# A change to a kernel

A Trainium2 kernel in raw Bass. Each change is traced through the code before it is run; then its result is given, and at the end why.

## The inputs

From the reference program:

~~~python
D_MODEL = 1024
BATCH = 1
SEQ = 256
DEPTH = 2
CHUNK = 64
SUB_CHUNK = 16
POOL_WIDTH = 512
POOL_GROUPS = 4
POOL_WINDOWS = (2, 4, 8, 16)
POOL_GROUP_DIM = POOL_WIDTH // POOL_GROUPS
HGRN_HEADS = 4
HGRN_EXPAND = 128
HGRN_HEAD_DIM = 128
HGRN_FORGET = HGRN_HEADS * HGRN_EXPAND
HGRN_INPUT = HGRN_HEADS * HGRN_HEAD_DIM
N_BRANCHES = 2
D_IN = POOL_WIDTH + 2 * HGRN_FORGET + 2 * HGRN_INPUT + N_BRANCHES * D_MODEL
D_FF = 2816
EPS = 1e-6
MEM_LEN = 256
BLOCK_Q = 128
H_A = 8
DH_A = 64
DC_A = 128
H_IDX = 8
DH_IDX = 64
TOPK_MAX = 256
H_SB = 8
DH_SB = 64
C_CONV = 512
CONV_W = 3
W_A = H_A * DH_A
W_SB = H_SB * DH_SB
W_BRANCH = 512
N_BRANCH = 3
H_X = 4
DH_X = 128
N_BUCKETS = 32
MAX_DISTANCE = 128
DN_ALPHA = (2 * DEPTH) ** 0.25
DN_BETA = (8 * DEPTH) ** -0.25
LN_EPS = 1e-5
N_LN = 4
SPLITS = (W_A, DC_A, H_IDX * DH_IDX, DH_IDX, H_IDX, W_SB, W_SB, W_SB,
          C_CONV, C_CONV, C_CONV, D_MODEL, D_MODEL, D_MODEL)
P_TOTAL = sum(SPLITS)
_drawn_inputs = setup_inputs
def setup_inputs(seed=0):
    out = dict(first_inputs(seed))
    for name, value in second_inputs(seed + 1).items():
        if name != "x":
            out[name + "_2"] = value
    return out
def setup_inputs(seed=0):
    import zlib
    import numpy as np
    out = dict(_drawn_inputs(seed))
    spreads = {}
    factors = {'lb_logits': 3.286, 'b_gate_2': 8.0, 'kv_norm_g_2': 8.0, 'rel_bias_2': 8.0}
    for name, (base, spread) in spreads.items():
        noise = np.random.default_rng([zlib.crc32(name.encode()), seed]).standard_normal(out[name].shape)
        drawn = base * np.exp(spread * noise) if base else spread * noise
        out[name] = __import__('jax').numpy.asarray(drawn.astype(out[name].dtype))
    for name, factor in factors.items():
        out[name] = (out[name] * factor).astype(out[name].dtype)
    return out
~~~

## The kernel

This version passes the check below. Parts that the changes do not touch are left out, as marked.

~~~python
import numpy as np
from contextlib import ExitStack
import concourse.bass as bass
from concourse import mybir
F32 = mybir.dt.float32
F32R = mybir.dt.float32r
U32 = mybir.dt.uint32
ACT = mybir.ActivationFunctionType
ALU = mybir.AluOpType
AXX = mybir.AxisListType.X
P = 128
S = 256
D = 1024
KD = D // P
DFF = 2816
KF = DFF // P
LAYERS = 2
# ... lines 18 to 23 left out
LEVELS = (64, 32, 16, 8, 4, 2, 1)
# ... lines 25 to 115 left out
        self.eng, self.sem, self.n, self.turn = eng, sem, 0, 0
# ... lines 117 to 123 left out
        self.before, used = [], [0] * RING
# ... lines 125 to 127 left out
def program(nc, t):
# ... lines 129 to 134 left out
    subs = ["ffn", "mix1", "ffn"] * 2 + ["ffn", "mix2", "cross", "ffn"] * 2
    base = [0]
    for kinds in (FFN, MIX1, FFN) * 2 + (FFN, MIX2, CROSS, FFN) * 2:
        base.append(base[-1] + len(kinds))
    n_subs = len(subs)
    n_norms = n_subs + 1
    n_chunks = base[n_subs]
    with ExitStack() as ctx:
        def sb(name, shape, dt=F32):
            return ctx.enter_context(nc.sbuf_tensor(name, shape, dt))
        def sem(name):
            return ctx.enter_context(nc.semaphore(name))
# ... lines 147 to 152 left out
        with nc.sbuf_tensor("h_parts", [P, 2, KF, S], F32R) as h_parts:
            h_hi, h_lo = h_parts[:, 0], h_parts[:, 1]
        with nc.sbuf_tensor("branches", [P, 2, 12, S], F32R) as branches:
            br_hi, br_lo = branches[:, 0], branches[:, 1]
            with nc.sbuf_tensor("gates", [P, 20, S], F32) as gates:
                pass
            with nc.sbuf_tensor("merged", [P, 2, 8, S], F32R) as merged:
# ... lines 160 to 162 left out
        ident = sb("ident", [P, P])
        ones = sb("ones", [P, P])
        mean_col = sb("mean_col", [P, 1])
        mean_head = sb("mean_head", [P, 1])
        with nc.sbuf_tensor("levels", [P, len(LEVELS) + 1, P], F32) as levels:
            with nc.sbuf_tensor("pool_w", [P, 4 * P], F32) as pool_w:
                pass
        with nc.sbuf_tensor("small2", [P, 1508], F32) as small2:
            pass
        ctx.enter_context(nc.sbuf_tensor("small_place", [P, 1536], F32))
        counts = sb("counts", [P, 4, 16])
        norm_g = sb("norm_g", [P, 15 * KD])
        norm_b = sb("norm_b", [P, 15 * KD])
        small = sb("small", [P, 32])
        diag = sb("diag", [P, 2 * S])
        sm = sb("sm", [P, 128])
        cols1 = sb("cols1", [P, LAYERS, 3, HEADS1])
# ... lines 180 to 185 left out
        loaded = [sem(f"loaded{i}") for i in range(RING)]
        hi_done, lo_done, chunk_done = sem("hi_done"), sem("lo_done"), sem("chunk_done")
        acc_taken = [sem(f"acc_taken{i}") for i in range(RING)]
        x_loaded, consts_loaded, consts_set = sem("x_loaded"), sem("consts_loaded"), sem("consts_set")
        y_ready, sq_ready, stat_done, var_ready, sd_ready = (
# ... lines 191 to 197 stand in the diff
        out_stored, a_zeroed, pool_w_loaded, x_scaled = (
            sem(n) for n in ("out_stored", "a_zeroed", "pool_w_loaded", "x_scaled"))
        f_ln, k_exp, lb_ready = (sem(n) for n in ("f_ln", "k_exp", "lb_ready"))
        lb_exp, lb_logs = sem("lb_exp"), sem("lb_logs")
        la_d, la_ln, forget_ready = sem("la_d"), sem("la_ln"), sem("forget_ready")
        qog_tanh, qog_ready, v_ready = sem("qog_tanh"), sem("qog_ready"), sem("v_ready")
        u_ready, pooled_sum, pooled_ready, pool_mixed, pool_hi, pool_parts = (
            sem(n) for n in ("u_ready", "pooled_sum", "pooled_ready", "pool_mixed", "pool_hi", "pool_parts"))
        lev_d, lev_e, lev_q, lev_k, lev_done, lev_taken = (
            sem(n) for n in ("lev_d", "lev_e", "lev_q", "lev_k", "lev_done", "lev_taken"))
        gate_tanh, o_done, o_sq, o_stat, o_sd, o_diag, o_bc, ho_ready, ho_hi, ho_parts = (
            sem(n) for n in ("gate_tanh", "o_done", "o_sq", "o_stat", "o_sd", "o_diag", "o_bc", "ho_ready",
                             "ho_hi", "ho_parts"))
        o_var, o_copied, merged_ready, merged_hi, merged_parts = (
            sem(n) for n in ("o_var", "o_copied", "merged_ready", "merged_hi", "merged_parts"))
        names2 = ("small2_loaded rel_done rel_copied rel_loaded skew_stored bias_loaded iw_done iw_ready gate_bias "
# ... lines 214 to 219 left out
        e = {n: sem(n) for n in names2}
        names3 = "mem_loaded mem_hi mem_parts xl_done xmax_ready x_exp xp_ready xt_done xt_copied xo_done xo_hi xo_parts".split()
        e.update({n: sem(n) for n in names3})
        BIAS = tmp[:, 0:8]
# ... lines 224 to 232 left out
        SP = lambda n: gates[:, 12 + 2 * (n % 2):14 + 2 * (n % 2)].rearrange("p a b -> p (a b)")[:, 0:384]
# ... lines 234 to 242 left out
        MEM = [tmp[:, 20:22], tmp[:, 22:24], gates[:, 16:18], gates[:, 18:20]]
        skew = nc.dram_tensor("skew", (8, P * 384), F32, kind="Internal").ap()
        HOT = tmp[0:32, 40:42].rearrange("p a b -> p (a b)")[:, 0:384]
        REL = tmp[0:32, 12:16].rearrange("p a b -> p (a b)")
# ... lines 247 to 256 left out
        def flat(ap):
            return ap.rearrange("p a b -> p (a b)")
        def split_hi(act, c, slot, kind, turn=0, used=0):
            act.wait_ge(loaded[slot], 16 * (c // RING + 1) + turn * 16)
            if c >= RING:
                act.wait_ge(chunk_done, c - RING + 1 + used)
            n = kind * P
            nc.scalar.activation(w_hi[:, slot, 0:n], raw[:, slot, 0:n], ACT.Copy).then_inc(hi_done, 1)
        def split_lo(dve, c, slot, kind, turn=0, used=0):
            dve.wait_ge(hi_done, c + 1 + used)
            n = kind * P
            nc.vector.tensor_tensor(w_lo[:, slot, 0:n], raw[:, slot, 0:n], w_hi[:, slot, 0:n].bitcast(F32),
                                    ALU.subtract).then_inc(lo_done, 1)
# ... lines 270 to 272 left out
            def to(self, c):
                while self.next <= min(c, n_chunks - 1):
                    self.split(self.eng, self.next, self.next % RING, stream[self.next])
                    self.next += 1
        block = ctx.enter_context(nc.Block())
# ... lines 278 to 287 stand in the diff
                kind, k = stream[c], 1
                while c + k < n_chunks and stream[c + k] == kind:
                    k += 1
                w, at = t[f"w{kind}"], place[kind]
                def load(j, src, turn=0):
                    slot = (c + j) % RING
                    if c + j >= RING:
                        sp.wait_ge(lo_done, c + j - RING + 1 + RING * turn)
                    sp.dma_start(raw[:, slot, 0:kind * P], src).then_inc(loaded[slot], 16)
# ... lines 297 to 302 stand in the diff
                        for j in range(RING):
                            load(first + j, w[i * RING + (at + first + j)], i)
# ... lines 305 to 310 left out
            sp.wait_ge(x_new, KD * (n_norms - 6))
            sp.dma_start(t["out"], flat(x)).then_inc(out_stored, 16)
            sp.wait_ge(out_stored, 16)
        def y_event(N, n):
            if N == 0:
                return x_loaded, 16
            end = base[N]
            c = end - 2 * (KD - n) + 1 if subs[N - 1] == "ffn" else end - KD // 2 + n // 2
# ... lines 319 to 326 left out
        def _(pe):
# ... lines 328 to 338 left out
            def two_tiles(c, kt, src_hi, src_lo, used=0, turn=0, wait_k=None):
                chunk_ready(c, used, c, turn)
                slot = c % RING
                for tl in range(2):
                    for k in range(kt):
                        if tl == 0 and wait_k is not None:
                            wait_k(k)
                        last = mm3(acc[:, slot, tl * S:(tl + 1) * S], *wblock(slot, tl * kt + k),
                                   src_hi[:, k], src_lo[:, k], k == 0, k == kt - 1)
                last.then_inc(chunk_done, 1)
            def token_major(c):
                for half_ in range(2):
# ... lines 351 to 362 left out
                    last.then_inc(chunk_done, 1)
            def norm(N):
                for n in range(KD):
                    pe.wait_ge(sq_ready, KD * N + n + 1)
                    for tt in range(2):
                        if centred(N):
                            nc.tensor.matmul(stat[:, 2 * tt:2 * tt + 1], x[:, n, tt * P:(tt + 1) * P], mean_col[:, :],
                                             start=n == 0 and tt == 0, stop=n == 7, skip_group_check=True)
                        last = nc.tensor.matmul(stat[:, 2 * tt + 1:2 * tt + 2], SQ[:, n, tt * P:(tt + 1) * P],
# ... lines 372 to 380 stand in the diff
                    pe.wait_ge(x_parts, KD * s + k + 1)
                first = 0 if s else RING
                for j in range(first):
                    two_tiles(c0 + j, 8, x_hi, x_lo, wait_k=x_part if j == 0 else None)
                with pe.Fori(0, 5 - first // RING) as i:
                    for j in range(first, first + RING):
# ... lines 387 to 392 stand in the diff
                        c = c1 + j
# ... lines 394 to 401 left out
                        last.then_inc(chunk_done, 1)
            def mix1(s, l):
                c0 = base[s]
                def x_part(k):
                    pe.wait_ge(x_parts, KD * s + k + 1)
                for j in range(4):
                    two_tiles(c0 + j, 8, x_hi, x_lo, wait_k=x_part if j == 0 else None)
# ... lines 409 to 482 left out
            def bias_rows():
                pe.wait_ge(e["rel_loaded"], 32)
                for h in range(8):
                    if h >= 2:
                        pe.wait_ge(e["rel_copied"], h - 1)
                    nc.tensor.matmul(aux[:, h % 2, 0:384], REL[:, h * P:(h + 1) * P], HOT, start=True,
                                     stop=True).then_inc(e["rel_done"], 1)
            def mix2(s, l):
# ... lines 491 to 578 left out
                def arg(h):
# ... lines 580 to 584 left out
                    sp = SP(h)
# ... lines 586 to 651 left out
                    gate(n)
                    branch(n, (lambda k: pe.wait_ge(e["yb_parts"], 8 * l + 2 * k + 2)) if n == 8 else None)
# ... lines 654 to 663 stand in the diff
                            chunk_ready(c0 + 2, 0, c0 + 2 + tt)
                    chunk_ready(c0 + 2 + half_)
                    for tt in range(2):
                        for k in range(4):
                            kk = 4 * half_ + k
                            wh, wl = wblock((c0 + 2 + half_) % RING, k, 512)
                            out = acc[:, (c0 + 2 + tt) % RING, :]
                            nc.tensor.matmul(out, br_hi[:, kk, tt * P:(tt + 1) * P], wh, start=kk == 0, stop=False)
# ... lines 672 to 677 stand in the diff
                for q in range(6):
                    pe.wait_ge(acc_taken[(c0 + q) % RING], turns.before[c0 + q] + 1)
# ... lines 680 to 686 left out
                for n in range(4):
                    pe.wait_ge(e["xp_ready"], 4 * l + n + 1)
                    for q in range(4):
                        src = XL[:, 2 * n + q // 2, (q % 2) * P:(q % 2 + 1) * P]
                        last = nc.tensor.transpose(banks[n][:, q * P:(q + 1) * P], src, ident[:, :])
# ... lines 692 to 701 left out
                for j in range(4):
                    two_tiles(c0 + 6 + j, 4, br_hi[:, 8:12], br_lo[:, 8:12],
                              wait_k=(lambda k: pe.wait_ge(e["xo_parts"], 2 * l + k // 2 + 1)) if j == 0 else None)
            pe.wait_ge(consts_loaded, 16 * N_CONSTS)
# ... lines 706 to 713 stand in the diff
                    if subs[N] == "mix1":
                        mix1(N, subs[:N].count("mix1"))
                    if subs[N] == "mix2":
                        mix2(N, subs[:N].count("mix2"))
                    if subs[N] == "cross":
                        cross(N, subs[:N].count("cross"))
        @block.scalar
        def _(act):
            ac = Chain(act, a_chain)
            ahead = Ahead(act, split_hi)
            def square(N, n, turn=0, width=1, wait_turn=0):
                ev, val = y_event(N, n)
                act.wait_ge(ev, val + wait_turn)
# ... lines 727 to 732 stand in the diff
                for n in range(KD):
                    act.wait_ge(t_ready, KD * N + n + 1)
                    g = norm_g[:, KD * N + n:KD * N + n + 1]
                    if replaces(N):
                        nc.scalar.activation(x[:, n], T[:, n], ACT.Identity, scale=g,
                                             bias=norm_b[:, KD * N + n:KD * N + n + 1]).then_inc(x_new, 1)
                        if parts(N):
                            act.wait_ge(x_new, KD * (N - 6) + n + 1)
                            nc.scalar.activation(x_hi[:, n], x[:, n], ACT.Copy).then_inc(xh_ready, 1)
                    else:
                        nc.scalar.activation(x_hi[:, n], T[:, n], ACT.Copy, scale=g).then_inc(xh_ready, 1)
            def ffn(s, f):
                c0 = base[s]
                def pair(i, p, turn=0):
                    g = c0 + 2 * p
                    act.wait_ge(chunk_done, g + 1 + 4 * turn)
# ... lines 749 to 752 left out
                    nc.scalar.activation(h_hi[:, at], HID(p), ACT.Copy).then_inc(hid_hi, 1)
# ... lines 754 to 758 left out
                            split_hi(act, c + 4, c % RING, WIDE, turn=i, used=4 * i)
                ahead.next = c0 + 20
# ... lines 761 to 766 stand in the diff
                        square(s + 1, n, turn=2 * i, wait_turn=i)
                        for u in range(2):
# ... lines 769 to 779 stand in the diff
                    act.wait_ge(lb_ready, 2)
                    nc.scalar.activation(lbc[:, 8:10], lbc[:, 8:10], ACT.Ln).then_inc(lb_logs, 1)
                for p in range(2):
                    act.wait_ge(chunk_done, c0 + p + 1)
# ... lines 784 to 799 left out
                for p in range(2):
                    c = c0 + 2 + p
                    act.wait_ge(chunk_done, c + 1)
                    nc.scalar.activation(flat(QT[:, 2 * p:2 * p + 2]), acc[:, c % RING, :], ACT.Tanh, scale=0.5).then_inc(qog_tanh, 1)
                    ahead.to(c + 4)
                act.wait_ge(chunk_done, c0 + 5 + 1)
                for tt in range(2):
                    c = c0 + 4 + tt
                    nc.scalar.activation(flat(V[:, 2 * tt:2 * tt + 2]), acc[:, c % RING, :], ACT.Copy, scale=0.5).then_inc(acc_taken[c % RING], 1)
                ahead.to(c0 + 5 + 4)
                for p in range(2):
                    c = c0 + 6 + p
                    act.wait_ge(chunk_done, c + 1)
                    nc.scalar.activation(flat(U[:, 2 * p:2 * p + 2]), acc[:, c % RING, :], ACT.Copy).then_inc(acc_taken[c % RING], 1)
                    ahead.to(c + 4)
                for p in range(2):
                    c = c0 + 8 + p
                    act.wait_ge(chunk_done, c + 1)
                    nc.scalar.activation(flat(QT[:, 4 + 2 * p:6 + 2 * p]), acc[:, c % RING, :], ACT.Tanh, scale=0.5).then_inc(qog_tanh, 1)
                    ahead.to(c + 4)
                for g in range(4):
                    act.wait_ge(pool_mixed, 2 * l + g // 2 + 1)
                    nc.scalar.activation(br_hi[:, g], aux[:, g // 2, (g % 2) * S:(g % 2 + 1) * S], ACT.Copy,
                                         scale=cols1[:, l, 0, g:g + 1]).then_inc(pool_hi, 1)
# ... lines 824 to 830 left out
                for j in range(8):
# ... lines 832 to 834 left out
                    act.wait_ge(chunk_done, c + 1)
# ... lines 836 to 847 left out
                nc.scalar.activation(small[:, 16:24], small[:, 8:16], ACT.Sqrt).then_inc(o_sd, 1)
                ahead.to(c0 + 21 + 4)
                for p in range(2):
                    act.wait_ge(ho_ready, 2 * l + p + 1)
                    nc.scalar.activation(br_hi[:, 4 + 2 * p:6 + 2 * p], K[:, 2 * p:2 * p + 2], ACT.Copy).then_inc(ho_hi, 1)
                for j in range(4):
                    act.wait_ge(merged_ready, 4 * l + j + 1)
                    nc.scalar.activation(x_hi[:, 2 * j:2 * j + 2], T0[:, 2 * j:2 * j + 2], ACT.Copy, scale=0.5).then_inc(merged_hi, 1)
                    ahead.to(c0 + 22 + j + 4)
                for j in range(4):
# ... lines 858 to 873 stand in the diff
                ahead.to(c + 4)
            def mix2(s, l):
                c0 = base[s]
# ... lines 877 to 879 left out
                act.wait_ge(chunk_done, c + 1)
                ac(nc.scalar.activation(IK, acc[:, c % RING, 0:S], ACT.Copy))
                nc.scalar.activation(CKT, acc[:, c % RING, S:2 * S], ACT.Copy).then_inc(acc_taken[c % RING], 1)
# ... lines 883 to 888 left out
                nc.scalar.activation(CKS[:, 4:6], CKS[:, 2:4], ACT.Sqrt).then_inc(e["ck_sd"], 1)
# ... lines 890 to 897 left out
                nc.scalar.activation(CKF, aux[:, 0, 0:S], ACT.Copy).then_inc(e["ckf_ready"], 1)
# ... lines 899 to 904 left out
                for q in range(4):
                    act.wait_ge(e["lat_done"], 4 * l + q + 1)
                    h = 4 * (q // 2) + q % 2
                    nc.scalar.activation(QL[:, h:h + 3:2], aux[:, q % 2, :].rearrange("p (a b) -> p a b", a=2),
                                         ACT.Copy).then_inc(e["lat_ready"], 1)
# ... lines 910 to 912 left out
                nc.scalar.activation(br_hi[:, 8:10], CY, ACT.Copy).then_inc(e["conv_hi"], 1)
# ... lines 914 to 916 left out
                nc.scalar.activation(br_hi[:, 10:12], CY, ACT.Copy).then_inc(e["conv_hi"], 1)
# ... lines 918 to 955 left out
                for n in range(4):
# ... lines 957 to 959 left out
                    nc.scalar.activation(to, aux[:, g, :].rearrange("p (h t) -> p h t", h=4), ACT.Copy).then_inc(e["ol_ready"], 1)
                gate(1)
                for n in range(2):
                    act.wait_ge(e["ya_done"], 2 * l + n + 1)
                    nc.scalar.activation(br_hi[:, 2 * n:2 * n + 2].rearrange("p a b -> p (a b)"), aux[:, n, :], ACT.Copy).then_inc(e["ya_hi"], 1)
# ... lines 965 to 979 left out
                def heads_hi(h):
                    act.wait_ge(e["yb_done"], 8 * l + h + 1)
                    r = slice(64 * (h % 2), 64 * (h % 2) + 64)
                    nc.scalar.activation(br_hi[r, 4 + h // 2], (stat, bc)[h % 2][r, 0:S], ACT.Copy).then_inc(e["yb_hi"], 1)
# ... lines 984 to 997 left out
                for n in range(8, 12):
                    gate(n)
                    c = c0 + 18 + 2 * n
                    act.wait_ge(acc_taken[c % RING], turns.before[c] + 1)
# ... lines 1002 to 1015 stand in the diff
                for tt in range(2):
                    nc.scalar.activation(flat(XV[:, 2 * tt:2 * tt + 2]), acc[:, (c0 + 2 + tt) % RING, :], ACT.Copy)\
                        .then_inc(acc_taken[(c0 + 2 + tt) % RING], 1)
                ahead.to(c0 + 3 + 4)
                for j in range(2):
                    copy(c0 + 4 + j, XQ[:, 2 * j:2 * j + 2], float(P) ** -0.5)
                banks = [aux[:, 0, :], aux[:, 1, :], stat[:, :], bc[:, :]]
                for n in range(4):
                    act.wait_ge(e["xmax_ready"], 4 * l + n + 1)
                    for hh in range(2):
                        nc.scalar.activation(XL[:, 2 * n + hh], banks[n][:, hh * S:(hh + 1) * S], ACT.Exp,
                                             bias=MX[:, 2 * n + hh:2 * n + hh + 1],
                                             accum_out=SUM[:, 2 * n + hh:2 * n + hh + 1]).then_inc(e["x_exp"], 1)
                for n in range(4):
                    act.wait_ge(e["xt_done"], 4 * l + n + 1)
                    nc.scalar.activation(flat(XPT[:, 2 * n:2 * n + 2]), banks[n], ACT.Copy).then_inc(e["xt_copied"], 1)
# ... lines 1032 to 1048 stand in the diff
                    if subs[N] == "mix1":
                        mix1(N, subs[:N].count("mix1"))
                    if subs[N] == "mix2":
                        mix2(N, subs[:N].count("mix2"))
                    if subs[N] == "cross":
                        cross(N, subs[:N].count("cross"))
        @block.vector
        def _(dve):
# ... lines 1057 to 1059 left out
            def norm(N):
                dve.wait_ge(stat_done, N + 1)
                eps = EPS2 if centred(N) else EPS1
                if centred(N):
                    vc(V_.tensor_copy(small[:, 4:6], stat[:, 0:4:2]))
# ... lines 1065 to 1067 left out
                    V_.scalar_tensor_tensor(small[:, 0:2], stat[:, 1:4:2], eps, small[:, 6:8], ALU.add,
                                            ALU.subtract).then_inc(var_ready, 1)
                else:
                    V_.tensor_scalar(small[:, 0:2], stat[:, 1:4:2], eps, None, ALU.add).then_inc(var_ready, 1)
# ... lines 1072 to 1089 left out
                def lo(n):
                    if not parts(N):
                        return
                    dve.wait_ge(xh_ready, KD * N + n + 1)
# ... lines 1094 to 1103 left out
            def ffn(s, f):
                c0 = base[s]
                def pair(p, turn=0):
                    g = c0 + 2 * p
                    dve.wait_ge(acc_taken[g % RING], turns.before[g] + 1 + turn)
                    dve.wait_ge(chunk_done, g + 2 + 4 * turn)
# ... lines 1110 to 1127 left out
                def sum_tile(n, turn=0, tile=0):
                    b = c1 + 2 * n + 1
                    dve.wait_ge(chunk_done, b + 1 + 4 * turn)
# ... lines 1131 to 1144 left out
                for n in range(6, 8):
                    sum_tile(n)
# ... lines 1147 to 1152 stand in the diff
                    L = lambda j: lbc[:, j, :]
                    vc(V_.tensor_tensor(L(0), lo0, lo1, ALU.max))
                    vc.settle()
                    vc(V_.tensor_tensor(L(2), lo0, L(0), ALU.subtract))
                    V_.tensor_tensor(L(3), lo1, L(0), ALU.subtract).then_inc(lb_ready, 1)
# ... lines 1158 to 1167 left out
                    vc(V_.tensor_tensor(L(6), L(6), L(5), ALU.subtract))
# ... lines 1169 to 1175 left out
                for p in range(2):
# ... lines 1177 to 1179 left out
                    dve.wait_ge(chunk_done, c + 1)
# ... lines 1181 to 1312 left out
                V_.tensor_scalar(small[:, 8:16], stat[:, 0:8], EPS1, None, ALU.add).then_inc(o_var, 1)
# ... lines 1314 to 1317 left out
                V_.tensor_tensor(flat(QT[:, 4:8]).rearrange("p (a b) -> p a b", a=8),
                                 ident[:, None, :].to_broadcast([P, 8, P]),
                                 small[:, 8:16, None].to_broadcast([P, 8, P]), ALU.mult).then_inc(o_diag, 1)
# ... lines 1321 to 1326 left out
                for p in range(2):
                    dve.wait_ge(ho_hi, 2 * l + p + 1)
                    V_.tensor_tensor(br_lo[:, 4 + 2 * p:6 + 2 * p], K[:, 2 * p:2 * p + 2],
                                     br_hi[:, 4 + 2 * p:6 + 2 * p].bitcast(F32), ALU.subtract).then_inc(ho_parts, 1)
                for j in range(4):
                    c = c0 + 22 + j
                    t0, t1 = flat(T0[:, 2 * j:2 * j + 2]), flat(T1[:, 2 * j:2 * j + 2])
                    dve.wait_ge(chunk_done, c + 1)
# ... lines 1335 to 1339 left out
                    V_.scalar_tensor_tensor(flat(x_lo[:, 2 * j:2 * j + 2]), t0, 0.5, flat(x_hi[:, 2 * j:2 * j + 2]).bitcast(F32),
                                            ALU.mult, ALU.subtract).then_inc(merged_parts, 1)
                    ahead.to(c + 4)
                for j in range(4):
                    c = c0 + 26 + j
                    dve.wait_ge(chunk_done, c + 1)
# ... lines 1346 to 1354 stand in the diff
                    if j == 0:
# ... lines 1356 to 1361 stand in the diff
                for j in range(3):
                    ahead.to(c0 + j + 4)
# ... lines 1364 to 1392 left out
                def conv(p):
# ... lines 1394 to 1396 left out
                    dve.wait_ge(chunk_done, c + 2)
# ... lines 1398 to 1463 left out
                def branch(n):
# ... lines 1465 to 1477 left out
                    if n >= 8:
                        dve.wait_ge(acc_taken[c % RING], turns.before[c] + 1)
                        dve.wait_ge(e["mg_hi"], 4 * l + n - 7)
                        V_.scalar_tensor_tensor(flat(mg_lo[:, 2 * n - 16:2 * n - 14]), m, 0.5,
                                                flat(mg_hi[:, 2 * n - 16:2 * n - 14]).bitcast(F32), ALU.mult,
                                                ALU.subtract).then_inc(e["mg_parts"], 1)
# ... lines 1484 to 1487 left out
                for n in range(2):
                    dve.wait_ge(e["ya_hi"], 2 * l + n + 1)
                    V_.tensor_tensor(flat(br_lo[:, 2 * n:2 * n + 2]), aux[:, n, :], flat(br_hi[:, 2 * n:2 * n + 2]).bitcast(F32),
                                     ALU.subtract).then_inc(e["ya_parts"], 1)
# ... lines 1492 to 1495 left out
                def heads_lo(h):
                    dve.wait_ge(e["yb_hi"], 8 * l + h + 1)
                    r = slice(64 * (h % 2), 64 * (h % 2) + 64)
                    V_.tensor_tensor(br_lo[r, 4 + h // 2], (stat, bc)[h % 2][r, 0:S], br_hi[r, 4 + h // 2].bitcast(F32),
                                     ALU.subtract).then_inc(e["yb_parts"], 1)
# ... lines 1501 to 1512 left out
                    step(q)
# ... lines 1514 to 1526 stand in the diff
                for n in range(4):
                    dve.wait_ge(e["xl_done"], 4 * l + n + 1)
                    vc(V_.tensor_reduce(MX[:, 2 * n:2 * n + 2], banks[n][:, :].rearrange("p (h t) -> p h t", h=2), AXX, ALU.max))
                    vc.settle()
                    V_.tensor_scalar(MX[:, 2 * n:2 * n + 2], MX[:, 2 * n:2 * n + 2], -1.0, None, ALU.mult).then_inc(e["xmax_ready"], 1)
                for n in range(4):
                    dve.wait_ge(e["x_exp"], 8 * l + 2 * n + 2)
                    vc(V_.reciprocal(RIN[:, 2 * n:2 * n + 2], SUM[:, 2 * n:2 * n + 2]))
                    vc.settle()
                    V_.tensor_tensor(XL[:, 2 * n:2 * n + 2], XL[:, 2 * n:2 * n + 2],
                                     RIN[:, 2 * n:2 * n + 2, None].to_broadcast([P, 2, S]), ALU.mult).then_inc(e["xp_ready"], 1)
                for p in range(2):
# ... lines 1539 to 1555 stand in the diff
                    if subs[N] == "mix1":
                        mix1(N, subs[:N].count("mix1"))
                    if subs[N] == "mix2":
                        mix2(N, subs[:N].count("mix2"))
                    if subs[N] == "cross":
                        cross(N, subs[:N].count("cross"))
        @block.gpsimd
        def _(pool):
            gc = Chain(pool, g_chain)
            G_ = nc.gpsimd
            def mix1(s, l):
                c0 = base[s]
                pool.wait_ge(x_parts, KD * (s + 1))
# ... lines 1569 to 1589 left out
            def load_small(l, s):
                pool.wait_ge(x_parts, KD * (s + 1))
                pool.dma_start(small2[:, :], t["small2"][l]).then_inc(e["small2_loaded"], 16)
            def scale_x(s):
                pool.wait_ge(x_parts, KD * (s + 1))
                if subs[s] == "mix2":
                    pool.wait_ge(e["iw_done"], subs[:s].count("mix2") + 1)
                G_.tensor_scalar(x[:, :, :], x[:, :, :], ALPHA, 0.0, ALU.mult, ALU.add).then_inc(x_scaled, 1)
            def mix2(s, l):
# ... lines 1599 to 1602 left out
                G_.affine_select(out=SC[:, P:384], in_=SC[:, P:384], pattern=[[-1, S]], compare_op=ALU.is_ge,
                                 fill=HIDDEN, base=P, channel_multiplier=1).then_inc(e["score_masked"], 1)
                pool.wait_ge(e["pen_ready"], l + 1)
                gc(G_.affine_select(out=PEN[:, 0:P], in_=PEN[:, 0:P], pattern=[[-1, P]], compare_op=ALU.is_ge,
                                    fill=-1e30, base=0, channel_multiplier=1))
                G_.affine_select(out=PEN[:, P:384], in_=PEN[:, P:384], pattern=[[-1, S]], compare_op=ALU.is_ge,
                                 fill=-1e30, base=P, channel_multiplier=1).then_inc(e["pen_masked"], 1)
                def strict(v, done):
                    for q, a in enumerate((0, S)):
                        ins = G_.affine_select(out=v[:, a:a + P], in_=v[:, a:a + P], pattern=[[1, P]],
                                               compare_op=ALU.is_gt, fill=0.0, base=0, channel_multiplier=-1)
# ... lines 1614 to 1617 left out
                for h in range(8):
# ... lines 1619 to 1621 left out
                    if h < 7:
                        pool.wait_ge(e["sp_ready"], 8 * l + h + 2)
# ... lines 1624 to 1639 stand in the diff
                if subs[N] == "mix2":
                    mix2(N, subs[:N].count("mix2"))
                if subs[N] == "cross":
                    cross(N, subs[:N].count("cross"))
# ... lines 1644 to 1650 stand in the diff
    packed = pack(i)
    a = {f"w{k}": v for k, v in packed.items()}
    a["x"] = np.ascontiguousarray(i["x"][0].T.reshape(KD, P, S).transpose(1, 0, 2)).reshape(P, -1)
# ... lines 1654 to 1656 left out
    gains.append(i["final_norm"])
    for l in range(LAYERS):
        gains += [i["ln_g_2"][l, n] for n in range(4)]
    a["norm_g"] = columns(np.stack(gains))
    bias = [np.zeros(D, np.float32)] * 7 + [i["ln_b_2"][l, n] for l in range(LAYERS) for n in range(4)]
    a["norm_b"] = columns(np.stack(bias))
    a["cols1"] = columns(np.stack([i["pool_scale"], i["hgrn_norm"], i["lb_logits"]], 1))
    a["pool_w"] = np.ascontiguousarray(i["pool_w"].transpose(0, 2, 1, 3)).reshape(LAYERS, P, 4 * P)
    a.update(constants())
    a["mem"] = np.ascontiguousarray(i["mem_2"][0].T.reshape(KD, P, S).transpose(1, 0, 2)).reshape(P, -1)
# ... lines 1667 to 1683 left out
~~~

## The check

Each version is built for the chip and then run in the instruction-level simulator with its race detector on. The run must end, and the outputs must be finite and agree with the reference within bounds. A version can fail by a data race, a semaphore race, a deadlock, NaN or inf, wrong values, a read of memory that it has not written, or a refusal by the build. The simulator fills memory that was never written with NaN and refuses most reads of bytes that still belong to an earlier tile.

## Change 1, to the kernel above

~~~diff
--- before.py
+++ after.py
@@ -191,7 +191,7 @@
             sem(n) for n in ("y_ready", "sq_ready", "stat_done", "var_ready", "sd_ready"))
         diag_ready, bc_done, t_ready, xh_ready, x_parts = (
             sem(n) for n in ("diag_ready", "bc_done", "t_ready", "xh_ready", "x_parts"))
-        x_new = sem("x_new")
+        x_new, mixer_loaded, table_chosen = sem("x_new"), sem("mixer_loaded"), sem("table_chosen")
         silu_ready, hid_ready, hid_hi, hid_parts = (
             sem(n) for n in ("silu_ready", "hid_ready", "hid_hi", "hid_parts"))
         v_chain, a_chain, g_chain, p_chain = (sem(n) for n in ("v_chain", "a_chain", "g_chain", "p_chain"))
@@ -278,10 +278,8 @@
         @block.sync
         def _(sp):
             sp.dma_start(flat(x), t["x"]).then_inc(x_loaded, 16)
-            for name, to in (("ident", ident), ("levels", levels), ("counts", counts), ("norm_g", norm_g),
-                             ("norm_b", norm_b), ("cols1", cols1)):
-                n = "p a b -> p (a b)" if len(to.shape) == 3 else "p a b c -> p (a b c)"
-                sp.dma_start(to[:] if len(to.shape) == 2 else to[:].rearrange(n), t[name]).then_inc(consts_loaded, 16)
+            sp.dma_start(ident[:, :], t["ident"]).then_inc(consts_loaded, 16)
+            sp.dma_start(norm_g[:, :], t["norm_g"]).then_inc(consts_loaded, 16)
             place = {WIDE: 0, DOWN: 0, HALF: 0}
             c = 0
             while c < n_chunks:
@@ -297,6 +295,11 @@
                 first = RING if c == 0 else 0
                 for j in range(first):
                     load(j, w[at + j])
+                if c == 0:
+                    sp.dma_start(flat(levels), t["levels"]).then_inc(mixer_loaded, 16)
+                    sp.dma_start(flat(counts), t["counts"]).then_inc(mixer_loaded, 16)
+                    sp.dma_start(cols1[:].rearrange("p a b c -> p (a b c)"), t["cols1"]).then_inc(mixer_loaded, 16)
+                    sp.dma_start(norm_b[:, :], t["norm_b"]).then_inc(mixer_loaded, 16)
                 rounds = (k - first) // RING
                 if rounds > 1:
                     with sp.Fori(0, rounds) as i:
@@ -372,9 +375,15 @@
                                                 mean_col[:, :], start=n == 0 and tt == 0 and not centred(N),
                                                 stop=n == 7, skip_group_check=True)
                 last.then_inc(stat_done, 1)
+                is_cross = N < n_subs and subs[N] == "cross"
+                if is_cross:
+                    memory_keys(N, subs[:N].count("cross"), 0)
                 width = 2 * S if centred(N) else S
                 pe.wait_ge(diag_ready, N + 1)
                 nc.tensor.matmul(bc[:, 0:width], ones[:, :], diag[:, 0:width], start=True, stop=True).then_inc(bc_done, 1)
+                if is_cross:
+                    memory_keys(N, subs[:N].count("cross"), 1)
+                    memory_values(N)
             def ffn(s, f):
                 c0 = base[s]
                 def x_part(k):
@@ -387,6 +396,8 @@
                         two_tiles(c0 + j, 8, x_hi, x_lo, used=4 * i, turn=i, wait_k=x_part if j == 0 else None)
                 for j in range(20, 22):
                     two_tiles(c0 + j, 8, x_hi, x_lo)
+                if s == 6:
+                    bias_rows()
                 c1 = c0 + UP_CHUNKS
                 with pe.Fori(0, 4) as i:
                     for j in range(4):
@@ -654,10 +665,11 @@
                 for j in range(4):
                     two_tiles(c0 + 41 + j, 8, mg_hi, mg_lo,
                               wait_k=(lambda k: pe.wait_ge(e["mg_parts"], 4 * l + k // 2 + 1)) if j == 0 else None)
-            def cross(s, l):
+            def memory_keys(s, l, j):
+                two_tiles(base[s] + j, 8, br_hi, br_lo,
+                          wait_k=(lambda k: pe.wait_ge(e["mem_parts"], 4 * l + k // 2 + 1)) if j == 0 else None)
+            def memory_values(s):
                 c0 = base[s]
-                for j in range(2):
-                    two_tiles(c0 + j, 8, br_hi, br_lo, wait_k=(lambda k: pe.wait_ge(e["mem_parts"], 4 * l + k // 2 + 1)) if j == 0 else None)
                 for half_ in range(2):
                     for tt in range(2):
                         if half_ == 0:
@@ -672,6 +684,8 @@
                             nc.tensor.matmul(out, br_lo[:, kk, tt * P:(tt + 1) * P], wh, start=False, stop=False)
                             last = nc.tensor.matmul(out, br_hi[:, kk, tt * P:(tt + 1) * P], wl, start=False, stop=kk == 7)
                     last.then_inc(chunk_done, 1)
+            def cross(s, l):
+                c0 = base[s]
                 for j in range(2):
                     two_tiles(c0 + 4 + j, 8, x_hi, x_lo,
                               wait_k=(lambda k: pe.wait_ge(x_parts, KD * s + k + 1)) if j == 0 else None)
@@ -706,8 +720,6 @@
             pe.wait_ge(consts_set, 3)
             for N in range(n_norms):
                 norm(N)
-                if N == 6:
-                    bias_rows()
                 if N < n_subs:
                     if subs[N] == "ffn":
                         ffn(N, subs[:N].count("ffn"))
@@ -727,6 +739,12 @@
                 nc.scalar.activation(SQ[:, n:n + width] if isinstance(turn, int) else SQ[:, bass.ds(n + turn, 1)],
                                      x[:, n:n + width] if isinstance(turn, int) else x[:, bass.ds(n + turn, 1)],
                                      ACT.Square).then_inc(sq_ready, width)
+            def choose_sqrt():
+                if choices:
+                    act.wait_ge(table_chosen, len(choices))
+                choices.append(1)
+                nc.scalar.activation(small[:, 31:32], mean_col[:, :], ACT.Sqrt).then_inc(table_chosen, 1)
+            choices = []
             def norm(N):
                 act.wait_ge(var_ready, N + 1)
                 nc.scalar.activation(small[:, 2:4], small[:, 0:2], ACT.Sqrt).then_inc(sd_ready, 1)
@@ -761,6 +779,9 @@
                 for p in range(8, 11):
                     for u in pair(0, p):
                         ahead.to(c0 + 2 * p + u + 4)
+                if s == 6:
+                    bias_rows()
+                choose_sqrt()
                 c1 = c0 + UP_CHUNKS
                 with act.Fori(0, 3) as i:
                     for n in range(2):
@@ -769,11 +790,16 @@
                             c = c1 + 2 * n + u
                             split_hi(act, c + 4, c % RING, DOWN, turn=i, used=4 * i)
                 ahead.next = c1 + 16
+                if s == 6:
+                    act.wait_ge(e["skew_stored"], 16)
+                    act.dma_start(BIAS, skew[:, P:P + P * 383].rearrange("h (p w) -> p h w", w=383)[:, :, 0:S])\
+                        .then_inc(e["bias_loaded"], 16)
                 for n in range(6, 8):
                     square(s + 1, n)
                     ahead.to(c1 + 2 * n + 1 + 4)
             def mix1(s, l):
                 c0 = base[s]
+                act.wait_ge(mixer_loaded, 16 * N_MIXER)
                 if l:
                     act.wait_ge(lb_ready, 1)
                     nc.scalar.activation(lbc[:, 2:4], lbc[:, 2:4], ACT.Exp).then_inc(lb_exp, 1)
@@ -858,16 +884,11 @@
                     square(s + 1, 2 * j, width=2)
                     ahead.to(c0 + 26 + j + 4)
             def bias_rows():
-                act.wait_ge(x_parts, KD * 6 + 1)
-                act.dma_start(HOT, t["onehot"]).then_inc(e["rel_loaded"], 16)
-                act.dma_start(REL, t["rel"]).then_inc(e["rel_loaded"], 16)
                 for h in range(8):
                     act.wait_ge(e["rel_done"], h + 1)
                     nc.scalar.activation(STAGE[:, h * 384:(h + 1) * 384], aux[:, h % 2, 0:384], ACT.Copy).then_inc(e["rel_copied"], 1)
                 act.wait_ge(e["rel_copied"], 8)
                 act.dma_start(skew.rearrange("h (p w) -> p h w", p=P), STAGE.rearrange("p (h w) -> p h w", h=8)).then_inc(e["skew_stored"], 16)
-                act.wait_ge(e["skew_stored"], 16)
-                act.dma_start(BIAS, skew[:, P:P + P * 383].rearrange("h (p w) -> p h w", w=383)[:, :, 0:S]).then_inc(e["bias_loaded"], 16)
             def copy(c, to, scale=1.0):
                 act.wait_ge(chunk_done, c + 1)
                 nc.scalar.activation(flat(to), acc[:, c % RING, :], ACT.Copy, scale=scale).then_inc(acc_taken[c % RING], 1)
@@ -1002,14 +1023,15 @@
                     nc.scalar.activation(mg_hi[:, 2 * n - 16:2 * n - 14], MG[:, 2 * n - 16:2 * n - 14], ACT.Copy,
                                          scale=0.5).then_inc(e["mg_hi"], 1)
                     branch(n)
+                choose_sqrt()
+                act.wait_ge(chunk_done, c0 + 40 + 1)
+                act.wait_ge(e["mem_loaded"], 32 * (l + 1))
                 for j in range(4):
+                    nc.scalar.activation(br_hi[:, 2 * j:2 * j + 2], MEM[j], ACT.Copy).then_inc(e["mem_hi"], 1)
                     square(s + 1, 2 * j, width=2)
                     ahead.to(c0 + 41 + j + 4)
             def cross(s, l):
                 c0 = base[s]
-                for q in range(4):
-                    act.wait_ge(e["mem_loaded"], 32 * (l + 1))
-                    nc.scalar.activation(br_hi[:, 2 * q:2 * q + 2], MEM[q], ACT.Copy).then_inc(e["mem_hi"], 1)
                 for j in range(2):
                     copy(c0 + j, XK[:, 2 * j:2 * j + 2])
                 act.wait_ge(chunk_done, c0 + 4)
@@ -1032,17 +1054,19 @@
                 for p in range(2):
                     act.wait_ge(e["xo_done"], 2 * l + p + 1)
                     nc.scalar.activation(flat(br_hi[:, 8 + 2 * p:10 + 2 * p]), aux[:, p, :], ACT.Copy).then_inc(e["xo_hi"], 1)
+                choose_sqrt()
                 for j in range(4):
                     square(s + 1, 2 * j, width=2)
                     ahead.to(c0 + 6 + j + 4)
-            ahead.to(3)
-            act.wait_ge(consts_loaded, 16 * N_CONSTS)
             for n in range(KD):
                 square(0, n)
+            act.wait_ge(consts_set, 3)
+            choose_sqrt()
+            act.wait_ge(consts_loaded, 16 * N_CONSTS)
             for N in range(n_norms):
                 norm(N)
-                if N == 6:
-                    bias_rows()
+                if N == 0:
+                    ahead.to(3)
                 if N < n_subs:
                     if subs[N] == "ffn":
                         ffn(N, subs[:N].count("ffn"))
@@ -1147,6 +1171,7 @@
                     ahead.to(c1 + 2 * n + 1 + 4)
             def mix1(s, l):
                 c0 = base[s]
+                dve.wait_ge(mixer_loaded, 16 * N_MIXER)
                 hg = lambda h: cols1[:, l, 1, h:h + 1]
                 if l:
                     lo0, lo1 = cols1[:, 0, 2, :], cols1[:, 1, 2, :]
@@ -1346,9 +1371,7 @@
                     xt = flat(x[:, 2 * j:2 * j + 2])
                     V_.tensor_tensor(xt, xt, acc[:, c % RING, :], ALU.add).then_inc(acc_taken[c % RING], 1)
                     ahead.to(c + 4)
-            def bias_rows():
-                pass
-            def add_out(s, c0, n_out):
+            def add_out(s, c0, memory=None):
                 for j in range(4):
                     c = c0 + j
                     dve.wait_ge(chunk_done, c + 1)
@@ -1356,6 +1379,10 @@
                         dve.wait_ge(x_scaled, s - 5)
                     xt = flat(x[:, 2 * j:2 * j + 2])
                     V_.tensor_tensor(xt, xt, acc[:, c % RING, :], ALU.add).then_inc(acc_taken[c % RING], 1)
+                    if memory is not None:
+                        dve.wait_ge(e["mem_hi"], 4 * memory + j + 1)
+                        V_.tensor_tensor(br_lo[:, 2 * j:2 * j + 2], MEM[j], br_hi[:, 2 * j:2 * j + 2].bitcast(F32),
+                                         ALU.subtract).then_inc(e["mem_parts"], 1)
                     ahead.to(c + 4)
             def mix2(s, l):
                 c0 = base[s]
@@ -1514,13 +1541,9 @@
                 for n in range(8, 12):
                     gate(n)
                     branch(n)
-                add_out(s, c0 + 41, s + 1)
+                add_out(s, c0 + 41, l)
             def cross(s, l):
                 c0 = base[s]
-                for q in range(4):
-                    dve.wait_ge(e["mem_hi"], 4 * l + q + 1)
-                    V_.tensor_tensor(br_lo[:, 2 * q:2 * q + 2], MEM[q], br_hi[:, 2 * q:2 * q + 2].bitcast(F32),
-                                     ALU.subtract).then_inc(e["mem_parts"], 1)
                 for j in range(6):
                     ahead.to(c0 + j + 4)
                 banks = [aux[:, 0, :], aux[:, 1, :], stat[:, :], bc[:, :]]
@@ -1539,17 +1562,16 @@
                     dve.wait_ge(e["xo_hi"], 2 * l + p + 1)
                     V_.tensor_tensor(flat(br_lo[:, 8 + 2 * p:10 + 2 * p]), aux[:, p, :],
                                      flat(br_hi[:, 8 + 2 * p:10 + 2 * p]).bitcast(F32), ALU.subtract).then_inc(e["xo_parts"], 1)
-                add_out(s, c0 + 6, s + 1)
-            dve.wait_ge(consts_loaded, 16 * N_CONSTS)
+                add_out(s, c0 + 6)
             V_.memset(ones[:, :], 1.0).then_inc(consts_set, 1)
             V_.memset(mean_col[:, :], 1.0 / D).then_inc(consts_set, 1)
             V_.memset(mean_head[:, :], 1.0 / P).then_inc(consts_set, 1)
-            ahead.to(3)
             dve.wait_ge(consts_set, 3)
+            dve.wait_ge(consts_loaded, 16 * N_CONSTS)
             for N in range(n_norms):
                 norm(N)
-                if N == 6:
-                    bias_rows()
+                if N == 0:
+                    ahead.to(3)
                 if N < n_subs:
                     if subs[N] == "ffn":
                         ffn(N, subs[:N].count("ffn"))
@@ -1624,16 +1646,19 @@
                         strict(SP(h + 1), e["sp_masked"])
                     pool.wait_ge(e["a_exp"], 8 * l + h + 1)
                     strict(AW(h), e["a_masked"])
-            def cross(s, l):
                 pool.wait_ge(e["yb_parts"], 8 * (l + 1))
                 for half_, to in enumerate((tmp[:, 20:24], gates[:, 16:20])):
                     src = t["mem"][:, half_ * 4 * S:(half_ + 1) * 4 * S].rearrange("p (a b) -> p a b", a=4)
                     pool.dma_start(to, src).then_inc(e["mem_loaded"], 16)
+            def cross(s, l):
                 scale_x(s)
                 if l == 0:
                     load_small(1, s)
             for N in range(n_norms - 1):
                 if N == 6:
+                    pool.wait_ge(x_parts, KD * 6 + 1)
+                    pool.dma_start(HOT, t["onehot"]).then_inc(e["rel_loaded"], 16)
+                    pool.dma_start(REL, t["rel"]).then_inc(e["rel_loaded"], 16)
                     load_small(0, 6)
                 if subs[N] == "mix1":
                     mix1(N, subs[:N].count("mix1"))
@@ -1644,7 +1669,8 @@
                 if subs[N] == "ffn" and N >= 6:
                     scale_x(N)
 UNITS = [(7, 0), (7, 1)] + [(li, hp) for li in (0, 1, 2, 3, 4, 5, 6, 8) for hp in range(2)]
-N_CONSTS = 6
+N_CONSTS = 2
+N_MIXER = 4
 HIDDEN, TAKEN = -3.0e38, -3.3e38
 def host(i):
     i = {k: np.asarray(v) for k, v in i.items()}
~~~

### Trace

1. The hunks, in order.
 - Two new semaphores: `mixer_loaded`, `table_chosen`.
 - SP: `ident` and `norm_g` stay on `consts_loaded`. `levels`, `counts`, `cols1`, `norm_b` go on `mixer_loaded`, after the first RING weight loads.
 - PE: `memory_keys` and `memory_values` move into `norm` of a cross, around the `bc` matmul. `bias_rows` moves into ffn(6), after the up chunks.
 - ACT: `choose_sqrt` writes `small[:, 31:32]`. `bias_rows` moves to after the pairs, and the BIAS load follows the down Fori. mix1 waits on `mixer_loaded`. The memory copies to `br_hi` move to the end of mix2. `ahead.to(3)` follows norm(0).
 - DVE: mix1 waits on `mixer_loaded`, `add_out` makes the memory `br_lo`, and the start is reordered.
 - Pool: it loads HOT and REL. The memory DMA moves from the head of cross to the tail of mix2.
 - `N_CONSTS` becomes 2 and `N_MIXER` 4.

2. Constants. Two DMAs give `consts_loaded` 32, and PE, ACT and DVE wait for 16*2 = 32. Four DMAs give `mixer_loaded` 64, and ACT and DVE wait for 64. Both waits are for the full total, so no partial DMA count can satisfy them; the Trainium skill's "DMA: Bandwidth & Descriptors" says only the full increment means landed data. Is `norm_b` read early? It is read where `replaces(N)` holds. The x_new index `KD * (N - 6)` makes N = 6 the first, which comes after ACT's mix1(1) wait. `cols1` is read on ACT and DVE behind their new waits. Does PE or Pool read `levels` or `counts` with no wait? Those mix1 lines are left out. The PE data they work with comes from DVE or ACT semaphores after the wait, as far as names such as `forget_ready` show.

3. Start-up. ACT squares x after `x_loaded`, waits `consts_set` 3, then reads `mean_col`. DVE's three memsets give 3 before its own waits, so there is no circular wait. PE norm(0) waits for the constants and `sq_ready`; both arrive without any split. ACT and DVE split chunks 0..3 after norm(0). PE's ffn(0) chunk 0 waits for them, and nothing in norm(0) needs a chunk. The ffn Fori splits `c + 4`, so chunks 0..3 must precede it, and they do.

4. `choose_sqrt`. The first call has no wait, and call k waits for `table_chosen` k-1, raised by the preceding call. No call stands inside a Fori, so Python's count equals the run-time count. The printed columns of `small` in use are 0:8, 8:16 and 16:24; column 31 appears in no other printed line. The operands are SBUF fp32 and the input is positive (1/1024), which is legal and finite.

5. Memory copies against readers of `br_hi`. The last branch chunk, n = 11, is c0+18+22 = c0+40. ACT waits `chunk_done, c0 + 40 + 1`, so PE has finished index 40. Chunks 41..44 read `mg_hi` and `mg_lo`. Does `merged` overlap `branches`? It is allocated while `branches` is open, so it lies elsewhere. `merged` takes 16 tiles, the same start as `gates`, hence gates 0:16; MEM uses gates 16:20. The overwrite is ordered and disjoint.

6. The loop at the end of mix2, for a cycle. Trip j = 0: ACT raises `mem_hi` to 4l+1, then square waits for DVE's add of pair 0. DVE waits for chunk 41, adds, raises `acc_taken`, then waits `mem_hi` 4l+1, already raised. Trip 1 has the same shape, and trip 3 needs `mem_hi` 4l+4, raised before square 6. ACT splits chunks 45..48, and chunk 48 needs chunk 44 done. PE needs `mg_parts`, `lo_done` and the free slots for chunks 41..44, all from work before this loop. No cycle.

7. The cross norm. base[cross] = c0+45, so mix2's splits 45..48 are exactly cross chunks 0..3. Their PSUM slots were those of 41..44, released by `add_out`. `memory_keys(0)` waits for the slot, `lo_done` and `mem_parts`, all from work before the norm. It uses `acc`, not `stat` or `bc`, while DVE reads `stat`. Keys 1 and the values fill the remaining three slots. PE reaches chunk 4 only after x_parts and ACT's `copy` frees slot 0; ACT's copy follows its own norm, whose `bc_done` PE gives before keys 1. No circular wait.

8. Lost ordering: `mem_parts` used to follow DVE's norm, so ACT's write of XK used to follow DVE's last reads. Could XK now overwrite T under DVE? In a cross norm `replaces` is true, so ACT reads T itself in earlier instructions, after `t_ready`. The printed lower-part scheme there waits on `xh_ready`, but its operands are partly left out. MEM itself is consumed before `mem_parts`, which the keys await. MEM cannot share with SQ or T either, since formerly it stayed live through the norm.

9. Memory DMA. Pool formerly issued it at the head of `cross`, directly after mix2 and behind `yb_parts` 8(l+1). It now has the same wait at mix2's tail, so its start hardly moves. The targets 32 and 64 match two DMAs per layer.

10. Bias rows. PE waits `rel_loaded` 32, and Pool raises it with two DMAs. PE h = 0,1 writes aux 0,1; h = 2 waits `rel_copied` 1, and h = 7 waits 6. ACT waits `rel_done` h+1, ending at 8. ACT finishes pair(10) before this, and PE has issued all 22 up chunks, so both arrive. The store waits `rel_copied` 8, and the BIAS read of `skew` waits `skew_stored` 16, so the DRAM read follows the write.

11. Lifetimes of HOT (tmp 40:42), REL (tmp 12:16) and STAGE. They now coexist with HID and SQ of ffn(6). Pool's DMA waits only x_parts 49, whereas ACT used to issue it after its whole norm(6), including the last T reads. Overlap with T or HID would be a race. The places of T, HID, SQ and STAGE are left out, so no printed line shows an overlap. BIAS is tmp 0:8 and is kept for both layers, so the later load hits nothing that ffn uses.

12. Weighing. Counts, slots and wait chains agree in every printed place. The riskiest new access is ACT's early overwrite of `br_hi[:, 0:8]`, closed by `act.wait_ge(chunk_done, c0 + 40 + 1)`. What remains is a possible data race over hidden `tmp` offsets around HOT, REL and STAGE. The forecast is a pass, with that race as the main doubt.

Verdict before the run: it passes the check (chance of passing: 68 in 100).

### Result

The version passed the check.

## Why change 1 passed

A near version failed with a data race:

~~~text
RaceCondition: Single-core race (core 0)
READ(mean_col) without proper synchronization with prior op WRITE(mean_col) which is DVE instruction #2, but this READ is only synchronized with DVE instructions through #0.
Prior Instruction I-17644 : DVE Memset out=[dt.float32@mean_col_set:[[1, 128], [1, 1]]] mode=Const constant=981467136  update:S[consts_set]++1
Current Instruction I-14359 : ACT Activation out=[dt.float32@small_set+31:[[32, 128], [1, 1]]] in=[dt.float32@mean_col_set:[[1, 128], [1, 1]], 0, 1, 0] func=ActivationFunctionType.Sqrt  update:S[table_chosen]++1
~~~

From that version to this one:

~~~diff
--- before.py
+++ after.py
@@ -1061,4 +1061,5 @@
             for n in range(KD):
                 square(0, n)
+            act.wait_ge(consts_set, 3)
             choose_sqrt()
             act.wait_ge(consts_loaded, 16 * N_CONSTS)
~~~

The start is where this version could most easily break. `mean_col` is filled by DVE: `V_.memset(mean_col[:, :], 1.0 / D).then_inc(consts_set, 1)`. The new `choose_sqrt()` makes ACT a reader of it: `nc.scalar.activation(small[:, 31:32], mean_col[:, :], ACT.Sqrt)`.

The squares before it wait only on x, whose `x_loaded` comes from SP's DMA, so they order nothing against DVE. `act.wait_ge(consts_set, 3)` does: the three memsets raise it by 1 each, so 3 means all have completed. DVE issues them before any wait of its own in the changed start, so ACT cannot hang there.

The near version lacked just this line. Its message names the pair: the DVE Memset I-17644 of `mean_col`, which updates `consts_set`, and the ACT Sqrt I-14359, synchronized with DVE only through #0. The later `act.wait_ge(consts_loaded, 16 * N_CONSTS)` stands after the read and counts DMAs.

The rule is in the message, and the architecture page of the Trainium skill agrees: engines run in parallel and synchronize only through semaphores. On a chip, without the wait, the Sqrt could read unwritten bytes; its result in column 31 has no printed reader, so harm to the output is unlikely (not run).

The trace in hindsight. The forecast was right. Step 3 decided it: ACT "waits `consts_set` 3, then reads `mean_col`", with three memsets giving 3. Step 12 ranked another access as riskiest, the `br_hi` overwrite; its line `act.wait_ge(chunk_done, c0 + 40 + 1)` is real, and 18 + 2*11 = 40 recounts. Steps 2, 8 and 11 rested partly on left-out lines; step 4 on printed uses of `small` alone. The pass leaves the HOT, REL and STAGE doubt without a reported race in the simulator; it does not print their places.

To carry over. When a change adds an early instruction only to choose an activation table, check its dummy operand like any other read: find the engine that writes it and the wait on that write's semaphore ahead of the read.
